# A change to a kernel

A Trainium2 kernel in raw Bass. Each change is traced through the code before it is run; then its result is given, and at the end why.

## The inputs

From the reference program:

~~~python
D_MODEL = 1024
BATCH = 1
SEQ = 1024
DEPTH = 1
ATTN_HEADS = 4
HEAD_DIM = 64
V_DIM = 2 * HEAD_DIM
ATTN_WIDTH = ATTN_HEADS * V_DIM
QK_WIDTH = ATTN_HEADS * 2 * HEAD_DIM
POOL_WINDOWS = (2, 4, 8, 16)
POOL_GROUPS = len(POOL_WINDOWS)
POOL_GROUP_DIM = 128
POOL_WIDTH = POOL_GROUPS * POOL_GROUP_DIM
N_BRANCHES = 2
GATE_WIDTH = N_BRANCHES * D_MODEL
IN_COLS = 2 * QK_WIDTH + ATTN_WIDTH + POOL_WIDTH + GATE_WIDTH
D_FF = 4 * D_MODEL
BLOCK_Q = 128
EPS = 1e-6
NEG_BIG = -1e30
kernel_name = "hybrid_diffattn_pool_gated_block"
_drawn_inputs = setup_inputs
def setup_inputs(seed: int = 0) -> dict:
    key = jax.random.key(seed)
    ks = jax.random.split(key, 20)
    f = jnp.float32
    nrm = lambda k, shape, s: jax.random.normal(k, shape, f) * s
    return {
        "x": jax.random.normal(ks[0], (BATCH, SEQ, D_MODEL), f),
        "norm1_g": 1.0 + nrm(ks[1], (DEPTH, D_MODEL), 0.1),
        "w_in": nrm(ks[2], (DEPTH, D_MODEL, IN_COLS), D_MODEL ** -0.5),
        "b_gate": nrm(ks[3], (DEPTH, GATE_WIDTH), 0.1),
        "q_norm_g": 1.0 + nrm(ks[4], (DEPTH, HEAD_DIM), 0.1),
        "k_norm_g": 1.0 + nrm(ks[5], (DEPTH, HEAD_DIM), 0.1),
        "lam_params": nrm(ks[6], (DEPTH, 4, HEAD_DIM), 0.1),
        "subln_g": 1.0 + nrm(ks[7], (DEPTH, V_DIM), 0.1),
        "pool_w": nrm(ks[8], (DEPTH, POOL_GROUPS, POOL_GROUP_DIM, POOL_GROUP_DIM), POOL_GROUP_DIM ** -0.5),
        "pool_scale": 1.0 + nrm(ks[9], (DEPTH, POOL_WIDTH), 0.1),
        "w_up_attn": nrm(ks[10], (DEPTH, ATTN_WIDTH, D_MODEL), ATTN_WIDTH ** -0.5),
        "w_up_pool": nrm(ks[11], (DEPTH, POOL_WIDTH, D_MODEL), POOL_WIDTH ** -0.5),
        "w_o": nrm(ks[12], (DEPTH, D_MODEL, D_MODEL), D_MODEL ** -0.5),
        "norm2_g": 1.0 + nrm(ks[13], (DEPTH, D_MODEL), 0.1),
        "w_mlp_in": nrm(ks[14], (DEPTH, D_MODEL, D_FF), D_MODEL ** -0.5),
        "w_mlp_out": nrm(ks[15], (DEPTH, D_FF, D_MODEL), D_FF ** -0.5),
    }
def setup_inputs(seed=0):
    import zlib
    import numpy as np
    out = dict(_drawn_inputs(seed))
    spreads = {}
    factors = {}
    for name, (base, spread) in spreads.items():
        noise = np.random.default_rng([zlib.crc32(name.encode()), seed]).standard_normal(out[name].shape)
        drawn = base * np.exp(spread * noise) if base else spread * noise
        out[name] = __import__('jax').numpy.asarray(drawn.astype(out[name].dtype))
    for name, factor in factors.items():
        out[name] = (out[name] * factor).astype(out[name].dtype)
    return out
~~~

## The kernel

This version passes the check below. Parts that the changes do not touch are left out, as marked.

~~~python
from contextlib import ExitStack
import concourse.bass as bass
from concourse import mybir
F32 = mybir.dt.float32
F32R = mybir.dt.float32r
ALU = mybir.AluOpType
ACT = mybir.ActivationFunctionType
AX = mybir.AxisListType
P = 128
KB = 1024
def trunk_layer(nc, x, norm1_g, w_in, b_gate, q_norm_g, k_norm_g, lam_params, subln_g,
                pool_w, pool_scale, w_up_attn, w_up_pool, w_o, norm2_g, w_mlp_in, w_mlp_out, y):
# ... lines 13 to 15 left out
    HEADS = w_up_attn.shape[1] // VDIM
# ... lines 17 to 22 left out
    T = SEQ // P
# ... lines 24 to 42 left out
    with ExitStack() as ctx:
# ... lines 44 to 241 left out
        ROWS = HEADS * T
        STEPS = ROWS // 2
        W_LAG, O_LAG, SUM_LAG, N_LAG = 2, 3, 4, 5
        ALL_ROWS = ROWS + N_LAG
        def tile_of(u):
            return u // 2 % T
        def head_of(u):
            return 2 * (u // (2 * T)) + u % 2
        def rows_at(g, lag):
            return 0 <= g - lag < ROWS
        def turns_at(g):
            return g < ROWS and g % 2 == 1 and g // 2 + 1 < STEPS
# ... lines 254 to 257 left out
        for g in range(ALL_ROWS):
            if turns_at(g):
                uses_bank(("qk", g // 2 + 1), 2)
            if rows_at(g, W_LAG):
                uses_bank(("w", g - W_LAG, 0), 1)
            if rows_at(g, W_LAG) and tile_of(g - W_LAG) >= 4:
                uses_bank(("w", g - W_LAG, 1), 1)
        def score_view(u, c):
            n = (tile_of(u) + 1) * P
            if tile_of(u) < 4:
                return bank[:, 2 * (u % 2) + c, 0:n]
            return bank[:, 2 * c:2 * c + 2, :].rearrange("p a b -> p (a b)")[:, 0:n]
        def last_w(u):
            return TB_USE["w", u, int(tile_of(u) >= 4)]
# ... lines 272 to 408 left out
        def _(sp):
# ... lines 410 to 428 left out
            def store_attn(u):
                h, t = head_of(u), tile_of(u)
                sp.wait_ge(out_free, u + N_LAG - O_LAG + 1)
# ... lines 432 to 461 left out
            for g in range(ROWS // 2 + N_LAG):
# ... lines 463 to 708 left out
        def _(pool):
# ... lines 710 to 752 left out
            for g in range(ALL_ROWS):
                if rows_at(g, SUM_LAG):
                    output_scale((g - SUM_LAG) % 4, g - SUM_LAG)
                if g < ROWS and g % 2 == 0 and 2 <= g // 2 + 1 < STEPS:
# ... lines 757 to 773 left out
        def _(act):
            def split_hi(number, r, loads, slot, used=None, used_n=0, width=BLOCK):
                act.wait_ge(raw_in[r], 16 * loads)
                if used is not None:
                    wait(act, used, used_n)
                nc.scalar.activation(slot[0][:, 0:width], raw[r][:, 0:width], ACT.Copy).then_inc(w_hi, 1)
            def x_square(t):
                act.wait_ge(x_in[t % 4], 16 * (t // 4 + 1))
                wait(act, x_squared, t)
                nc.scalar.activation(square1[:], x_tile[t % 4][:], ACT.Square,
                                     accum_out=x_ss[:, t:t + 1]).then_inc(x_squared, 1)
            def x_hi(t, bs=(0, 1)):
                for b in bs:
                    act.wait_ge(xT_full, 2 * t + b + 1)
                    nc.scalar.activation(featT[0][:, 4 * b:4 * b + 4, t * P:(t + 1) * P],
                                         k4(bank[:, x_bank(t, b), :], 4), ACT.Copy).then_inc(xT_hi, 1)
            def qk_take(n):
                act.wait_ge(qk_full, n + 1)
                wait(act, qk_summed, n)
                nc.scalar.activation(qk_square[n > 1][:].rearrange("p a b -> p (a b)"), bank[:, qk_bank(n), :],
                                     ACT.Square).then_inc(qk_squared, 1)
                if n > 1:
                    act.wait_ge(tb_full, TB_USE["qk", n - 2])
                nc.scalar.activation(qk_row[n % 2][:], bank[:, qk_bank(n), :], ACT.Copy).then_inc(qk_taken, 1)
            def qk_hi(n):
                act.wait_ge(tb_full, TB_USE["qk", n])
                if n == 0:
                    act.wait_ge(col_ready, 3)
                rows = slice(n % T * P, (n % T + 1) * P)
                nc.scalar.activation(qT[n % 2][0][:], k4(bank[:, TB, 0:2 * P], 2), ACT.Copy).then_inc(tb_hi, 1)
                nc.scalar.activation(kT[0][:, :, rows], k4(bank[:, TB, 2 * P:4 * P], 2), ACT.Copy,
                                     scale=k_scale).then_inc(tb_hi, 1)
            def take_pool(b):
                act.wait_ge(pooled_full, b + 1)
                nc.scalar.activation(xpT[:, GROUPS - 1 - b // 2, HALVES[b % 2]], bank[:, POOLED, :],
                                     ACT.Copy).then_inc(pooled_taken, 1)
            def exponential(c, u):
                n = (tile_of(u) + 1) * P
                act.wait_ge(max_ready, 2 * u + c + 1)
                wait(act, w_tok_ready, u)
                nc.scalar.activation(prob[c][:, 0:n], score_view(u, c),
                                     ACT.Exp, bias=neg_max[u % 2][:, c:c + 1],
                                     accum_out=exp_sum[u % 2][:, c:c + 1]).then_inc(exp_ready, 1)
            def weights_hi(u, c):
                n = min(tile_of(u) + 1, 4) if c == 0 else tile_of(u) - 3
                act.wait_ge(tb_full, TB_USE["w", u, c])
                wait(act, out_full, u)
                nc.scalar.activation(wT[c][0][:, 0:n, :], k4(bank[:, TB, 0:n * P], n), ACT.Copy).then_inc(tb_hi, 1)
            def output_norm(u):
                act.wait_ge(a_scaled, u + 1)
                nc.scalar.activation(attn_norm[u % 2][:], o_sum[u % 2][:], ACT.Copy,
                                     scale=a_scale[u % 2]).then_inc(a_normed, 1)
            def output_part(v):
                act.wait_ge(out_full, v + 1)
                wait(act, out_free, v)
                if v < ROWS:
                    last = nc.scalar.activation(o_part[:], bank[:, OUT, P:2 * P], ACT.Copy)
                u = v + O_LAG - N_LAG
                if u >= 0:
                    h, t = head_of(u), tile_of(u)
                    if h < 2:
                        wait(act, attn_out[u % 2], 16 * (u // 2))
                        dst = attn_kept[u % 2][:, 0, :]
                    else:
                        dst = attnT[h][0][:, t * P:(t + 1) * P]
                    last = nc.scalar.activation(dst, bank[:, OUT, 2 * P:3 * P], ACT.Copy, scale=sub_scale)
                last.then_inc(out_part, 1)
            def output_square(u):
                act.wait_ge(out_free, u + 1)
                wait(act, a_mean, u)
                wait(act, a_squared, u)
                nc.scalar.activation(o_square[:], o_sum[u % 2][:], ACT.Square, scale=recip[u % 8][:, 0:1],
                                     accum_out=a_ss).then_inc(a_squared, 1)
            def qk_weights_hi(h2, piece):
                r = piece if h2 == 0 else piece % 2
                loads = 3 if h2 == 0 else 6 + 2 * (piece // 2)
                used = () if h2 == 0 else (qk_full, T)
                split_hi(qk_w(h2, piece), r, loads, slots[piece], *used)
            def pool_weights_hi(g):
                if g == 0:
                    act.wait_ge(w_ready, qk_w(0, 3))
# ... lines 855 to 862 stand in the diff
                    if not odd and 2 <= s + 1 < STEPS:
                        qk_take(s + 1)
                    if turns_at(g):
                        qk_hi(s + 1)
                if g in POOL_W_ROWS:
                    pool_weights_hi(POOL_W_ROWS.index(g) + 1)
                if g in (12, 13):
                    qk_weights_hi(1, 2 * g - 24)
                    qk_weights_hi(1, 2 * g - 23)
                if g in FIRST_W_ROWS:
                    for p in range(4):
                        if FIRST_W_ROWS[p] == g:
                            split_hi(FIRST_W + p, p, RAW_LOADS[p], slots[p], qk_full, STEPS)
                if g in LATE_ROWS:
                    for p in range(4, GP):
                        if LATE_ROWS[p - 4] == g:
                            late_weights(p)
                if rows_at(g, W_LAG):
                    weights_hi(g - W_LAG, 0)
                if g < ROWS:
                    exponential(0, g)
                if rows_at(g, O_LAG) or rows_at(g, N_LAG):
# ... lines 885 to 890 stand in the diff
                    output_square(g - O_LAG)
                if g in POOL_ROWS:
                    take_pool(POOL_ROWS.index(g))
                if g == ROWS:
                    keep_first(2)
                    c11_sigmoid(0)
                if g == ROWS + 1:
                    c11_sigmoid(1)
                if g == ROWS + 2:
                    keep_first(4)
                    side_round(1)
                    c11_sigmoid(2)
                if g == ROWS + 3:
                    c11_sigmoid(3)
                    side_round(2)
                if g == ROWS + 4:
                    keep_first(6)
                    c11_sigmoid(4)
                    keep_first(7)
                    gate_w_round(0, G5)
            def v_w_hi(i):
                act.wait_ge(raw_in[i], 16)
                nc.scalar.activation(v_w[0][:, 2 * i:2 * i + 2, :], k4(raw[i][:], 2), ACT.Copy).then_inc(w_hi, 1)
            def v_hi_part(t):
                act.wait_ge(v_full, t + 1)
                nc.scalar.activation(v_tok[:, :, t, 0, :], k4(bank[:, v_bank(t), :], HEADS), ACT.Copy).then_inc(v_hi, 1)
            act.dma_start(g_one[:], norm1_g).then_inc(g_in, 16)
            act.wait_ge(x0_in, 16)
            nc.scalar.activation(square1[:, LOW], x_tile[0][:, LOW], ACT.Square, scale=float(D) ** -0.5, accum_out=x_ss_half)
            act.wait_ge(x_in[0], 16)
            nc.scalar.activation(square1[:, HIGH], x_tile[0][:, HIGH], ACT.Square, scale=float(D) ** -0.5,
                                 accum_out=x_ss[:, 0:1]).then_inc(x_squared, 1)
            def g1_copy(i):
                act.wait_ge(vec_full, i + 1)
                nc.scalar.activation(g1_row[:, HALVES[i]], bank[:, (TB, OUT)[i], :], ACT.Copy).then_inc(g1_ready, 1)
            v_w_hi(0)
            x_hi(0, (0,))
            v_w_hi(1)
            x_hi(0, (1,))
            g1_copy(0)
            x_square(1)
            g1_copy(1)
            v_w_hi(2)
            v_w_hi(3)
            x_hi(1)
            x_square(2)
            for t in range(T):
                if 0 < t < T - 1:
                    x_hi(t + 1)
                if t + 3 < T:
                    x_square(t + 3)
                v_hi_part(t)
                if t in (2, 3):
                    qk_weights_hi(0, 2 * t - 4)
                    qk_weights_hi(0, 2 * t - 3)
                if t == 4:
                    act.wait_ge(lam_step, 2)
                    nc.scalar.activation(lam_exp, lam_sum, ACT.Exp).then_inc(lam_exped, 1)
                if t in (5, 6):
                    qk_take(t - 5)
                if t == 6:
                    pool_weights_hi(0)
            qk_hi(0)
            def keep_first(p):
                act.wait_ge(first_done, first_number(p, 0))
                if p == 0:
                    act.wait_ge(tb_full, TB_USE["qk", STEPS - 2])
                elif p == GP - 1:
                    act.wait_ge(out_free, ROWS + 2)
                else:
                    act.wait_ge(tile_out[0], 16 * p)
                nc.scalar.activation(out_tile[out_pair(p)][:], bank[:, first_bank(p), :], ACT.Copy).then_inc(first_kept, 1)
            def c11_sigmoid(p):
                act.wait_ge(first_done, first_number(p, 1))
                if p == GP - 1:
                    act.wait_ge(out_full, ROWS + 2)
                elif p > 0:
                    act.wait_ge(tile_out[1], 16 * p)
                nc.scalar.activation(out_tile[out_pair(p) + 1][:], bank[:, first_bank(p), :], ACT.Sigmoid,
                                     bias=col[:, BG + 2 * p:BG + 2 * p + 1]).then_inc(c11_gate, 1)
# ... lines 971 to 1178 left out
        def _(dve):
# ... lines 1180 to 1192 left out
                    dve.wait_ge(xT_hi, 2 * t + b + 1)
                    dst = (slice(None), slice(4 * b, 4 * b + 4), slice(t * P, (t + 1) * P))
                    nc.vector.tensor_tensor(featT[1][dst], k4(bank[:, x_bank(t, b), :], 4), featT[0][dst],
                                            ALU.subtract).then_inc(xT_split, 1)
            def vectors():
                dve.wait_ge(vec_in, 16 * 8)
                pairs = lam_in[:].rearrange("p (a b) c -> p a b c", b=2)
                nc.vector.tensor_tensor(lam_prod[:], pairs[:, :, 0, :], pairs[:, :, 1, :], ALU.mult).then_inc(lam_step, 1)
                dve.wait_ge(lam_step, 1)
                nc.vector.tensor_reduce(lam_sum, lam_prod[:], AX.X, ALU.add).then_inc(lam_step, 1)
                dve.wait_ge(lam_exped, 1)
                nc.vector.tensor_tensor(lam_diff, lam_exp[:, 1:2], lam_exp[:, 0:1], ALU.subtract).then_inc(lam_step, 1)
                dve.wait_ge(lam_step, 3)
                nc.vector.tensor_scalar(neg_lam, lam_diff, -LAMBDA_INIT, None, ALU.add).then_inc(lam_step, 1)
                dve.wait_ge(lam_step, 4)
                dve.wait_ge(vec_full, 3)
                nc.vector.tensor_copy(col[:], bank[:, OUT, 0:N_ROWS]).then_inc(col_ready, 1)
                dve.wait_ge(col_ready, 1)
                nc.vector.scalar_tensor_tensor(k_scale, col[:, QG:QG + 1], float(HEAD) ** -0.5, col[:, KG:KG + 1],
                                               ALU.mult, ALU.mult).then_inc(col_ready, 1)
                nc.vector.tensor_scalar(sub_scale, col[:, SG:SG + 1], 1.0 - LAMBDA_INIT, None,
                                        ALU.mult).then_inc(col_ready, 1)
                dve.wait_ge(col_ready, 3)
            def qk_sum(n):
                dve.wait_ge(qk_squared, n + 1)
                nc.vector.tensor_reduce(qk_ss[n % 2], qk_square[n > 1][:], AX.X, ALU.add).then_inc(qk_summed, 1)
            def qk_norm(n):
                dve.wait_ge(qk_inv, n + 1)
                dve.wait_ge(qk_taken, n + 1)
                rows = qk_row[n % 2][:].rearrange("p (g c) -> p g c", c=HEAD)
                nc.vector.tensor_tensor(rows, rows, qk_rstd[n % 2].unsqueeze(2).to_broadcast([P, 8, HEAD]),
                                        ALU.mult).then_inc(qk_normed, 1)
            def qk_lo(n):
                rows = slice(n % T * P, (n % T + 1) * P)
                dve.wait_ge(tb_hi, TB_HI["qk", n])
                nc.vector.tensor_tensor(qT[n % 2][1][:], k4(bank[:, TB, 0:2 * P], 2), qT[n % 2][0][:], ALU.subtract)
                nc.vector.scalar_tensor_tensor(kT[1][:, :, rows], k4(bank[:, TB, 2 * P:4 * P], 2), k_scale,
                                               kT[0][:, :, rows], ALU.mult, ALU.subtract).then_inc(tb_free, 1)
            def weights_lo(u, c):
                n = min(tile_of(u) + 1, 4) if c == 0 else tile_of(u) - 3
                dve.wait_ge(tb_hi, TB_HI["w", u, c])
                nc.vector.tensor_tensor(wT[c][1][:, 0:n, :], k4(bank[:, TB, 0:n * P], n), wT[c][0][:, 0:n, :],
                                        ALU.subtract).then_inc(tb_free, 1)
            def mask_diagonal(u):
                t = tile_of(u)
                dve.wait_ge(score_full, 2 * u + 2)
                if u == 0:
                    dve.wait_ge(const_ready, 2)
                cols = slice(t % 4 * P, (t % 4 + 1) * P)
                diagonal = bank[:, 1:4:2, cols] if t >= 4 else bank[:, 2 * (u % 2):2 * (u % 2) + 2, cols]
                nc.vector.tensor_tensor(diagonal, diagonal, mask[:].unsqueeze(1).to_broadcast([P, 2, P]),
                                        ALU.add).then_inc(masked, 1)
            def row_max(c, u):
                dve.wait_ge(masked, u + 1)
                nc.vector.tensor_reduce(neg_max[u % 2][:, c:c + 1],
                                        score_view(u, c), AX.X, ALU.max, negate=True).then_inc(max_ready, 1)
            def coefficients(u):
                dve.wait_ge(exp_ready, 2 * u + 2)
                nc.vector.reciprocal(recip[u % 8], exp_sum[u % 2]).then_inc(coef_step, 1)
                dve.wait_ge(coef_step, 2 * u + 1)
                nc.vector.scalar_tensor_tensor(coef, exp_sum[u % 2][:, 0:1], neg_lam, recip[u % 8][:, 1:2],
                                               ALU.mult, ALU.mult).then_inc(coef_step, 1)
            def weights(u):
                n = (tile_of(u) + 1) * P
                dve.wait_ge(coef_step, 2 * u + 2)
                if u > 1:
                    dve.wait_ge(tb_full, last_w(u - 2))
                nc.vector.scalar_tensor_tensor(w_tok[u % 2][:, 0:n], prob[1][:, 0:n], coef, prob[0][:, 0:n],
                                               ALU.mult, ALU.add).then_inc(w_tok_ready, 1)
            def output_sum(v):
                dve.wait_ge(out_part, v + 1)
                if v < ROWS:
                    last = nc.vector.tensor_tensor(o_sum[v % 2][:], bank[:, OUT, 0:P], o_part[:], ALU.add)
                u = v + O_LAG - N_LAG
                if u >= 0:
                    h, t = head_of(u), tile_of(u)
                    cols = slice(t * P, (t + 1) * P)
                    hi, lo = ((attn_kept[u % 2][:, 0, :], attn_kept[u % 2][:, 1, :]) if h < 2 else
                              (attnT[h][0][:, cols], attnT[h][1][:, cols]))
                    last = nc.vector.scalar_tensor_tensor(lo, bank[:, OUT, 2 * P:3 * P], sub_scale, hi, ALU.mult, ALU.subtract)
# ... lines 1273 to 1280 stand in the diff
                    qk_sum(s + 1)
                if g in POOL_W_ROWS:
                    n = POOL_W_ROWS.index(g) + 1
                    split_lo(x_w(n), n % 2, x_slot)
                if g in (12, 13):
                    split_lo(qk_w(1, 2 * g - 24), 0, slots[2 * g - 24])
                    split_lo(qk_w(1, 2 * g - 23), 1, slots[2 * g - 23])
                if g in FIRST_W_ROWS:
                    for p in range(4):
                        if FIRST_W_ROWS[p] == g:
                            split_lo(FIRST_W + p, p, slots[p])
                if g in LATE_ROWS:
                    for p in range(4, GP):
                        if LATE_ROWS[p - 4] == g:
                            late_rest(p)
                if g < ROWS:
                    mask_diagonal(g)
                    row_max(0, g)
                    row_max(1, g)
                if rows_at(g, W_LAG):
                    weights_lo(g - W_LAG, 0)
                if rows_at(g, O_LAG) or rows_at(g, N_LAG):
                    output_sum(g - O_LAG)
                if g < ROWS:
                    if not odd and 2 <= s + 1 < STEPS:
# ... lines 1306 to 1311 stand in the diff
                if g == ROWS + 3:
                    side_rest(1)
                    side_add(7)
                if g == ROWS + 4:
                    side_rest(2)
                    gate_w_add(0, 0)
                    gate_w_add(0, 1)
            for i in range(16):
                nc.vector.memset(count_inv[:, i:i + 1], 1.0 / (i + 1))
            def x_norm_first(i):
                half = HALVES[i]
                dve.wait_ge(vec_full, i + 1)
                dve.wait_ge(x_inv, 1)
                nc.vector.scalar_tensor_tensor(h_row[0][:, half], x_tile[0][:, half], x_rstd[:, 0:1],
                                               bank[:, (TB, OUT)[i], :], ALU.mult, ALU.mult).then_inc(h_ready, 1)
            def v_w_lo(i):
                dve.wait_ge(w_hi, i + 1)
                cut = (slice(None), slice(2 * i, 2 * i + 2))
                nc.vector.tensor_tensor(v_w[1][cut], k4(raw[i][:], 2), v_w[0][cut], ALU.subtract).then_inc(w_ready, 1)
            def v_lo_part(t):
                dve.wait_ge(v_hi, t + 1)
                nc.vector.tensor_tensor(v_tok[:, :, t, 1, :], k4(bank[:, v_bank(t), :], HEADS), v_tok[:, :, t, 0, :],
                                        ALU.subtract).then_inc(v_ready, 1)
            x_norm_first(0)
            x_norm_first(1)
            v_w_lo(0)
            x_lo(0)
            v_w_lo(1)
            x_norm(1)
            v_w_lo(2)
            x_lo(1)
            v_w_lo(3)
            for t in range(T):
                if 0 < t < T - 1:
                    x_lo(t + 1)
                if t + 2 < T:
                    x_norm(t + 2)
                v_lo_part(t)
                if t == 4:
                    vectors()
                if t in (2, 3):
                    split_lo(qk_w(0, 2 * t - 4), 2 * t - 4, slots[2 * t - 4])
                    split_lo(qk_w(0, 2 * t - 3), 2 * t - 3, slots[2 * t - 3])
                if t == 6:
                    qk_norm(0)
                if t in (5, 6):
                    qk_sum(t - 5)
                if t == 6:
                    split_lo(x_w(0), 0, x_slot)
            qk_norm(1)
            qk_lo(0)
            step = [0]
            def pool_wait():
                dve.wait_ge(pool_step, step[0])
            def pool_inc(ins):
                step[0] += 1
                ins.then_inc(pool_step, 1)
            def sums(g):
                if g == 0:
                    dve.wait_ge(gate_done, MIXER0)
                src = xpT[:, g, :]
                for i in range(g + 1):
                    sh = 1 << i
                    dst = window[g] if i == g else window[2]
                    pool_inc(nc.vector.tensor_copy(dst[:, 0:sh], src[:, 0:sh]))
                    pool_inc(nc.vector.tensor_tensor(dst[:, sh:], src[:, sh:], src[:, 0:SEQ - sh], ALU.add))
                    pool_wait()
                    src = dst
            def means(g):
                w = 2 << g
                src = window_of(g)
                if g in POOL_GROUPS:
                    dve.wait_ge(wide_step, wide_steps[g] + 6)
                if g == 3:
                    last = wide_window[g][0]
                    pool_inc(nc.vector.tensor_copy(src[:, 0:8], last[:, 0:8]))
                    pool_inc(nc.vector.tensor_tensor(src[:, 8:], last[:, 8:], last[:, 0:SEQ - 8], ALU.add))
                    pool_wait()
                if g not in POOL_GROUPS:
                    sums(g)
# ... lines 1392 to 1409 left out
            def side_add(n):
# ... lines 1411 to 1413 left out
                if n == 1:
                    dve.wait_ge(score_full, 2 * ROWS)
                    mm = nc.vector.tensor_tensor(sum_22[:], h[:, bottom, HIGH], l[:, bottom, HIGH], ALU.add)
                elif n == 2:
                    dve.wait_ge(w_tok_ready, ROWS)
# ... lines 1419 to 1428 left out
                elif n == 6:
                    dve.wait_ge(tb_full, last_w(ROWS - 1))
# ... lines 1431 to 1855 left out
        def _(pe):
# ... lines 1857 to 1920 left out
            def weights_transpose(u, c):
                n = min(tile_of(u) + 1, 4) if c == 0 else tile_of(u) - 3
# ... lines 1923 to 1928 left out
            def first_product(n, step):
# ... lines 1930 to 1932 left out
                if step == 0 and i == 0:
                    pe.wait_ge(w_ready, FIRST_W + p)
                    pe.wait_ge(*((qk_taken, STEPS), (pooled_taken, 2 * GROUPS), (exp_ready, 2 * ROWS - 1),
                                 (exp_ready, 2 * ROWS - 1), (exp_ready, 2 * ROWS), (exp_ready, 2 * ROWS),
# ... lines 1937 to 1966 left out
            def outputs(v):
                h, t = head_of(v), tile_of(v)
# ... lines 1969 to 1971 left out
                if v < ROWS:
                    pe.wait_ge(tb_free, TB_USE["w", v, 0])
                for k in range(t + 1 if v < ROWS else 0):
# ... lines 1975 to 1981 left out
                u = v + O_LAG - N_LAG
# ... lines 1983 to 1986 left out
            def attend(g):
                parts = fill_of(g) if g < ROWS else [("first", KD * (g - ROWS + 2) + k) for k in range(KD)]
# ... lines 1989 to 1993 left out
                else:
                    if g < ROWS and (g % 2 == 0 or tile_of(g) >= 4):
                        scores(g)
                        if tile_of(g) < 4:
                            scores(g + 1)
                    early = 2 if turns_at(g) and tile_of(g) == 0 else 0
# ... lines 2000 to 2002 left out
                    middle = 2 if turns_at(g) else 0 if g < ROWS else 4
                    fill(parts[early:middle])
                if rows_at(g, O_LAG) or rows_at(g, N_LAG):
                    outputs(g - O_LAG)
                if rows_at(g, W_LAG):
                    weights_transpose(g - W_LAG, 0)
                fill(parts[middle:])
                if rows_at(g, W_LAG) and tile_of(g - W_LAG) >= 4:
                    weights_transpose(g - W_LAG, 1)
# ... lines 2012 to 2070 left out
            def gate_product(p, j):
# ... lines 2072 to 2077 left out
                else:
                    free, value = ((c11_gate, 2), (c11_gate, 1), (tb_free, len(TB_USE)), (out_free, ROWS + 2),
# ... lines 2080 to 2098 left out
            def attn_up(d):
                if d == 0:
                    pe.wait_ge(attn_in, 64)
                    pe.wait_ge(out_free, ROWS + 2)
# ... lines 2103 to 2118 left out
            for n in range(2 * (ALL_ROWS - ROWS) + 4, 2 * GP):
# ... lines 2120 to 2255 left out
~~~

## The check

Each version is built for the chip and then run in the instruction-level simulator with its race detector on. The run must end, and the outputs must be finite and agree with the reference within bounds. A version can fail by a data race, a semaphore race, a deadlock, NaN or inf, wrong values, a read of memory that it has not written, or a refusal by the build. The simulator fills memory that was never written with NaN and refuses most reads of bytes that still belong to an earlier tile. The race detector takes semaphore waits and drains, with what follows from them, as order. Queue order serves between TensorE's matmuls and transposes, except in the row-tile case below; on another engine it does not order a compute instruction's write after an earlier compute instruction's read, whatever the distance. It also counts as data races, when nothing orders them, two engines on one PSUM bank and 32-partition quadrant, reads included; two matmuls from different row tiles of one tiling mode into one bank and quadrant; and two Pool instructions in which different Q7 cores both read or both write the same 16 partitions, the cores being counted from each operand's start partition. A wait on an engine's compute instruction covers its earlier compute instructions. Most reads of SBUF or PSUM bytes last written under another tensor's name are refused, padding included.

## Change 1, to the kernel above

~~~diff
--- before.py
+++ after.py
@@ -855,8 +855,6 @@
                 split_hi(x_w(g), g % 2, (4, 4, 9, 9)[g], x_slot, pooled_full, 2 * g)
             def attend(g):
                 s, odd = divmod(g, 2)
-                if rows_at(g, O_LAG) and tile_of(g - O_LAG) >= 4:
-                    weights_hi(g - O_LAG, 1)
                 if g in KEEP_ROWS:
                     keep_first(KEEP_ROWS[g])
                 if g < ROWS:
@@ -885,6 +883,8 @@
                     output_part(g - O_LAG)
                 if g < ROWS:
                     exponential(1, g)
+                if rows_at(g, W_LAG) and tile_of(g - W_LAG) >= 4:
+                    weights_hi(g - W_LAG, 1)
                 if rows_at(g, SUM_LAG):
                     output_norm(g - SUM_LAG)
                 if rows_at(g, O_LAG):
@@ -1273,8 +1273,6 @@
                 last.then_inc(out_free, 1)
             def attend(g):
                 s, odd = divmod(g, 2)
-                if rows_at(g, O_LAG) and tile_of(g - O_LAG) >= 4:
-                    weights_lo(g - O_LAG, 1)
                 if turns_at(g):
                     qk_lo(s + 1)
                 if not odd and 2 <= s + 1 < STEPS:
@@ -1306,6 +1304,8 @@
                         qk_norm(s + 1)
                     coefficients(g)
                     weights(g)
+                if rows_at(g, W_LAG) and tile_of(g - W_LAG) >= 4:
+                    weights_lo(g - W_LAG, 1)
                 if g in (ROWS, ROWS + 1, ROWS + 2):
                     side_add(2 * (g - ROWS) + 1)
                     side_add(2 * (g - ROWS) + 2)
~~~

### Trace

1. Hunks in order.
- ACT `attend`, top: drops `weights_hi(g - O_LAG, 1)`, that is row g-3. It touches bank TB, `wT[1][0]`, and semaphores `tb_full`, `out_full`, `tb_hi`.
- ACT, after `exponential(1, g)`: adds `weights_hi(g - W_LAG, 1)`, row g-2.
- DVE `attend`, top: drops `weights_lo(g - O_LAG, 1)`. It touches TB, `wT[1][0]`, `wT[1][1]`, `tb_hi`, `tb_free`.
- DVE, after `weights(g)`: adds `weights_lo(g - W_LAG, 1)`.
No shape, bank, operand or allocation changes.

2. Is every row still handled once? Row u was handled at g = u+3 and is now at g = u+2. With HEADS = 4 and T = 8, ROWS = 32 and ALL_ROWS = 37. The first tile of 4 or more is u = 8, now at g = 10. The last is u = 31, now at g = 33. The guard `rows_at(g, W_LAG)` bounds both ends, so the counts match.

3. Does the order of TB uses still match the semaphore numbers? `uses_bank` numbers, per g, qk(g//2+1), w(g-2,0), w(g-2,1). ACT now runs `qk_hi`, `weights_hi(g-2,0)`, then `weights_hi(g-2,1)`. At g = 17 that is qk 9, w(15,0), w(15,1). DVE has the same order: `qk_lo`, `weights_lo(g-2,0)`, `weights_lo(g-2,1)`. Before, w(15,1) came at the top of g = 18, also ahead of the next TB use. `tb_hi` and `tb_free` therefore increment in the same sequence, and no wait changes its producer.

4. Can `wT[1]` be overwritten while PE reads row u-1? `weights_hi` keeps `wait(act, out_full, u)`. For u = 12 at g = 14 it needs `out_full` 12, which `outputs(11)` gives. PE runs `outputs(g - O_LAG)`, v = 11, in that same g = 14 before either transpose. The wait is satisfiable and orders the write. DVE writes `wT[1][1]` after `dve.wait_ge(tb_hi, TB_HI["w", u, c])`, whose ACT instruction followed that wait. This closes.

5. Does the ACT/DVE/PE loop close at g = 14? PE transposes w(12,0), finishes its fill, then transposes w(12,1). The second needs TB free of w(12,0), and `weights_lo(12,0)` precedes `coefficients(14)` on DVE. DVE's `weights(14)` already waits on `tb_full` for `last_w(12)`, the same transpose that the moved ACT instruction needs. ACT reaches it after `exponential(1,14)`, so `exp_ready` 30 has been issued and DVE is not starved. DVE then waits for the `tb_hi` that ACT has already reached. No cycle appears here.

6. Does PE need anything that ACT now issues after the moved block in the same g? Those are `output_norm(g-4)`, `output_square(g-3)`, `take_pool` and the tail work. The third part of PE `outputs(g-3)` concerns row g-5, whose `output_norm` is ACT's at g-1. That one stands behind w(g-3,1), transposed by PE at g-1. `output_part(g-3)` stays ahead of the moved block. For `take_pool`, a fill at the same g could wait on `pooled_taken`; the body of `fill_of` and the pooled product are left out, so that edge is neither shown nor excluded.

7. Is any order lost because `tb_hi` is raised earlier? A wait on it formerly covered `output_norm` and `output_square` of that g. Their input `o_sum[v % 2]` is rewritten by `output_sum(v)`, which waits `out_part` v+1. ACT's `output_part(v)` at g = v+3 follows `output_square(v-2)` at v+1 and `output_norm(v-2)` at v+2. The reuse is closed. `attn_norm` reuse is covered by `out_full`, waited in `output_part`.

8. Is order lost on the DVE side? Before the tail, nothing follows `weights(g)` in the iteration. At g = 33, `side_add(3)` and `side_add(4)` now follow `weights_lo(31,1)`, so `tb_free` at `len(TB_USE)` no longer covers them. That wait in `gate_product` guards bank use, and every TB read still precedes the increment. The side sums' consumers are in omitted lines. In the other direction, DVE at g = 34 formerly learned of ACT's g = 33 work by w(31,1); now `output_sum(31)` waits `out_part` 32, issued by ACT at g = 34, which covers it before the side adds.

9. Tail on ACT: at g = 32 `keep_first(2)` and `c11_sigmoid(0)` now follow w(30,1); at g = 33 `c11_sigmoid(1)` follows w(31,1). A PE wait on `c11_gate` 2 before the g = 33 transpose would close a cycle. The placement of those gate products is omitted. The printed `(tb_free, len(TB_USE))` beside it can only be met after w(31,1), which suggests a later place but does not prove it.

10. Are there PSUM conflicts on TB? ACT reads TB after `tb_full`, DVE after `tb_hi`, and PE's next transpose or qk use follows `tb_free`. One user at a time remains on the bank. The operands and engines are those of the old calls, so legality is unchanged.

11. No printed line yields a fault. The riskiest access is the earlier write of `wT[1][0]`, closed by `wait(act, out_full, u)` with PE's `outputs(u-1)` issued before the transposes. The residual risk is a cycle through the omitted fills or gate waits. The forecast is a pass.

Verdict before the run: it passes the check (chance of passing: 83 in 100).

### Result

The version passed the check.

## Why change 1 passed

A near version deadlocked:

~~~text
DeadlockException: Deadlock detected!
simulate(): machine quiescent with 31 timeline(s) still parked — deadlock:
  core 0 I-1097: parked on SemWait { wait: SyncWait { sync_type: semaphore, id: 162, ant_name: Some("qk_summed"), wait_mode: sem_ge_imm, wait_value: Some(3), wait_reg: None }, receive_overhead_ns: 35 }
  core 0 I-1596: parked on SemWait { wait: SyncWait { sync_type: semaphore, id: 176, ant_name: Some("w_tok_ready"), wait_mode: sem_ge_imm, wait_value: Some(1), wait_reg: None }, receive_overhead_ns: 8 }
[cut]
~~~

From that version to this one:

~~~diff
--- before.py
+++ after.py
@@ -1304,8 +1304,6 @@
                         qk_norm(s + 1)
                     coefficients(g)
+                    weights(g)
                 if rows_at(g, W_LAG) and tile_of(g - W_LAG) >= 4:
-                    weights_lo(g - W_LAG, 1)
-                    weights(g)
-                if g >= ROWS and rows_at(g, W_LAG):
                     weights_lo(g - W_LAG, 1)
                 if g in (ROWS, ROWS + 1, ROWS + 2):
~~~

The place most easily broken is the pairing inside DVE's `attend`. The moved guard `rows_at(g, W_LAG) and tile_of(g - W_LAG) >= 4` is false until g = 10, while `weights(g)` must run on every g below ROWS. This version keeps `weights(g)` beside `coefficients(g)`, outside that guard.

The near version had it under the guard, so `weights(0)` was never issued and `w_tok_ready` stayed at 0. The message shows a park on `w_tok_ready` at 1. ACT's `exponential(0, 1)` has that wait in `wait(act, w_tok_ready, u)`; the message names no engine, so this owner is likely. DVE's `coefficients(1)` then never sees `exp_ready` 4, and `qk_sum(2)` at g = 2 is never reached. That fits the park on `qk_summed` at 3, likely on Pool.

The rule comes from the code: a `wait_ge` needs its increments issued by something not behind it. The moved block itself stays ordered. TB uses keep the sequence w(u,0), w(u,1), and `wait(act, out_full, u)` precedes the write of `wT[1][0]`. `weights(g)` already waited on `last_w(g - 2)`, so `weights_lo(g - W_LAG, 1)` after it needs no later PE transpose.

On a chip. No chip run of this version is shown, and a pass in the simulator leaves that open.

The trace in hindsight. The forecast was right. Steps 3, 4 and 5 decided it: TB order, `wT[1]` reuse, and the loop at g = 14, where DVE "already waits on `tb_full` for `last_w(12)`" before the moved call. Recounted: first row 8 at g = 10, last row 31 at g = 33, qk 9 at g = 17, `exp_ready` 30 after g = 14.

Steps 4, 6, 8 and 9 leaned on omitted lines: the `out_full` increment, the fill bodies, the side sums' consumers and the placement of gate products. The pass settles those doubts for the simulator. The trace did not single out that `weights(g)` stays outside the new guard, which is what the near version got wrong.

To carry over. When a guarded block moves next to a call that must run every iteration, check that the call stays outside the guard, and trace the first iteration where the guard is false against the semaphore the call raises.
